# A change to a kernel

A Trainium2 kernel in raw Bass. Each change is traced through the code before it is run; then its result is given, and at the end why.

## The inputs

From the reference program:

~~~python
D_MODEL = 1024
BATCH = 1
SEQ = 256
DEPTH = 1
POOL_WINDOWS = (2, 4, 8, 16)
N_POOL_GROUPS = len(POOL_WINDOWS)
POOL_GROUP_DIM = D_MODEL // 8
POOL_WIDTH = N_POOL_GROUPS * POOL_GROUP_DIM
SSD_WIDTH = D_MODEL
SSD_HEAD_DIM = 64
SSD_HEADS = SSD_WIDTH // SSD_HEAD_DIM
SSD_GROUPS = 2
HEADS_PER_GROUP = SSD_HEADS // SSD_GROUPS
SSD_STATE = 128
SSD_CONV = 4
SSD_CHUNK = 128
CONV_DIM = SSD_WIDTH + 2 * SSD_GROUPS * SSD_STATE
MIX_WIDTH = POOL_WIDTH + SSD_WIDTH
IN_PROJ_DIM = POOL_WIDTH + SSD_WIDTH + CONV_DIM + SSD_HEADS
PEER_HEADS = 8
PEER_TOPK = 16
N_KEYS = 128
N_EXPERTS = N_KEYS * N_KEYS
D_KEY = 256
PEER_BLOCK = 128
N_MOD = 6
EPS = 1e-6
CHUNK = 64
LRU_WIDTH = D_MODEL
LRU_HEADS = 8
LRU_HEAD_DIM = LRU_WIDTH // LRU_HEADS
LRU_CONV = 4
LRU_C = 8.0
CONV_WIDTH = D_MODEL
CONV_GROUPS = 8
CONV_K = 3
N_BRANCHES = 2
IN_COLS = 2 * LRU_WIDTH + 3 * CONV_WIDTH + N_BRANCHES * D_MODEL
PEER_NKEYS = 128
PEER_N = PEER_NKEYS * PEER_NKEYS
PEER_DKEY = 256
def setup_inputs(seed=0):
    out = dict(first_inputs(seed))
    for name, value in second_inputs(seed + 1).items():
        if name != "x":
            out[name + "_2"] = value
    return out
def setup_inputs(seed=0):
    import zlib
    import numpy as np
    out = dict(_drawn_inputs(seed))
    spreads = {}
    factors = {'norm_mix': 2.856,
     'norm_ffn': 3.074,
     'pool_b': 3.633,
     'conv_b': 3.037,
     'ssd_norm': 3.465,
     'conv_a_b_2': 2.71,
     'b_a_2': 41.267,
     'b_x_2': 28.609,
     'final_g_2': 23.828,
     'd_skip': 19.202}
    for name, (base, spread) in spreads.items():
        noise = np.random.default_rng([zlib.crc32(name.encode()), seed]).standard_normal(out[name].shape)
        drawn = base * np.exp(spread * noise) if base else spread * noise
        out[name] = __import__('jax').numpy.asarray(drawn.astype(out[name].dtype))
    for name, factor in factors.items():
        out[name] = (out[name] * factor).astype(out[name].dtype)
    return out
~~~

## The kernel

This version passes the check below. Parts that the changes do not touch are left out, as marked.

~~~python
import numpy as np
import concourse.bass as bass
from concourse import mybir
from contextlib import ExitStack
P = 128
D = 1024
KC = D // P
T = 256
TT = T // P
POOL_W = (2, 4, 8, 16)
NPOOL = len(POOL_W)
UPAD = max(POOL_W)
SSD_TILES = 8
XBC_TILES = 12
HEADS = 16
HPG = 8
HD = 64
CH = 128
NCH = T // CH
TAPS = 4
# ... lines 21 to 26 left out
RING = 3
BLK = KC * P
# ... lines 29 to 33 left out
COL = {}
_at = 0
for _n, _w in _COLS:
    COL[_n] = (_at, _w)
    _at += _w
NCOL = _at
CIDENT, CONES, CMASK, CIOTA = 0, P, 2 * P, 3 * P
NCONST = 4 * P
def decoder_kernel(nc, A, out):
# ... lines 43 to 50 left out
    with ctx:
# ... lines 52 to 54 left out
        def S(name):
            if name not in sems:
                sems[name] = ctx.enter_context(nc.semaphore(name))
            return sems[name]
# ... lines 59 to 61 left out
        HC = KC // 2
        def normed(eng, tag, halves=2):
            eng.wait_ge(S("norm_done"), 2 * NORMED.index(tag) + halves)
        def split_ready(eng, tag, halves=2):
            eng.wait_ge(S("h_split"), 2 * SPLITS.index(tag) + halves)
        xT = sb("xT", [P, KC, T])
        h_hi = sb("h_hi", [P, KC, T], fp32r)
        h_lo = sb("h_lo", [P, KC, T], fp32r)
        prm = sb("prm", [P, NCOL])
        cst = sb("cst", [P, NCONST])
        ring = sb("ring", [P, RING, BLK])
# ... lines 73 to 80 left out
        mod = sb("mod", [P, 48])
        cact = sb("cact", [P, 8])
        epsc = sb("epsc", [P, 1])
        lru_s = sb("lru_s", [P, 8, 8])
        PS = [ctx.enter_context(nc.psum_tensor(f"ps{i}", [P, 512], fp32)) for i in range(8)]
        ident = cst[:, CIDENT:CIDENT + P]
# ... lines 87 to 89 left out
        def col(name, i, n=1):
            a = COL[name][0] + i
            return prm[:, a:a + n]
        def region(at, *shape):
            n = int(np.prod(shape))
            v = arena[:, at:at + n]
            if len(shape) == 2:
                return v.rearrange("p (a b) -> p a b", b=shape[1])
# ... lines 98 to 113 stand in the diff
        cbt = region(3328, 2, NCH * P)
        stT = region(3840, D)
        mixT = region(4864, NPOOL + SSD_TILES, T)
        tok = region(7936, 5, HEADS)
        seg = region(8192, 2, T)
        dec = region(8704, 2, T)
        mdec = region(9216, 2, T)
        ecs = region(9728, 2, P)
        cexp = region(9984, 2, P)
# ... lines 123 to 129 stand in the diff
        NC2 = TOPK * TOPK
        cand = region(12288, TT, PH, NC2)
        cand2 = region(16384, TT, PH, NC2)
        vv = region(20480, TT, LISTS, TOPK)
# ... lines 134 to 154 left out
        vb = region(12320, KC, T)
        cbv = region(14368, KC, TAPS_B - 1 + T)
        bb = region(20800, KC, T)
        gg = region(22848, KC, T)
# ... lines 159 to 164 stand in the diff
        first = {}
        def mark(label):
# ... lines 167 to 175 stand in the diff
        for m in range(KC):
            add("w_out", A["w_out"][m][:, 0:BLK])
            add("w_out", A["w_out"][m][:, BLK:BLK + 4 * P], 4 * P)
        PAIRS = NKEYS // 2
        TURNS = (PAIRS - AHEAD) // 2
        def peer_blocks(l):
            mark(f"wq{l}")
# ... lines 183 to 218 left out
        for _, _, _, who in blocks:
# ... lines 220 to 224 left out
        def slot(n):
            return n % RING
# ... lines 227 to 233 left out
        def wait_slot(eng, n):
            m = n - RING
            if m >= 0:
                if blocks[m][3]:
                    wait_parts(eng, m)
                else:
                    eng.wait_ge(S("block_used"), m + 1)
        def make_high(act, m, at=None):
            act.wait_ge(S(f"block_in{slot(m)}"), more_in(at) + 16 * (m // RING + 1))
            if at:
                act.wait_ge(S("block_used"), more(at) + (m - RING + 1))
            elif last_split(m) is not None:
                act.wait_ge(S("block_used"), last_split(m) + 1)
            nc.scalar.activation(ring_hi[:, part_slot(m), :], ring[:, slot(m), :],
                                 ACT.Copy).then_inc(S("high"), 1)
        def make_low(eng, ns, n, at=None):
            eng.wait_ge(S("high"), more(at) + (split_no[n] + 1))
            ns.tensor_tensor(ring_lo[:, part_slot(n), :], ring[:, slot(n), :],
                             ring_hi[:, part_slot(n), :].bitcast(fp32), ALU.subtract)\
                .then_inc(S(f"low_{blocks[n][3]}"), 1)
        def full(eng, n):
            eng.wait_ge(S(f"block_in{slot(n)}"), 16 * (n // RING + 1))
# ... lines 256 to 265 stand in the diff
            def experts(l):
                def table_load(name, i2, m, at=None):
                    if at:
                        sp.wait_ge(S(f"low_{blocks[m - RING][3]}"), more(at) + (low_no[m - RING] + 1))
                        src = A[f"{name}{l}"][ds(i2, 1), :, :].rearrange("a p n -> (a p) n")
                    else:
                        wait_slot(sp, m)
                        src = A[f"{name}{l}"][i2]
                    sp.dma_start(ring[:, slot(m), :], src).then_inc(S(f"block_in{slot(m)}"), 16)
# ... lines 275 to 282 left out
                def z_load(p, at=None):
                    if p >= 3:
                        sp.wait_ge(S(f"wf_ready{l}"), more_pairs(at) + (p - 2))
                    src = A[f"z{l}"][ds(more_pairs(at) + p, 1), :, :].rearrange("a p n -> (a p) n") if at \
                        else A[f"z{l}"][p]
                    sp.dma_start(z_back[p % 3], src).then_inc(S(f"z_in{l}_{p % 3}"), 16)
# ... lines 289 to 292 left out
                sp.wait_ge(S(f"g_ps{l}"), T // 4)
                for k in range(2):
                    sp.wait_ge(S(f"z_out{l}_{k}"), 16 * AHEAD_TOP // 2)
# ... lines 296 to 300 left out
                with sp.Fori(0, 5) as q:
                    for p in range(3, 9):
                        up_loads(p, (q, 12))
                        if p == 8:
                            for k in range(2):
                                sp.wait_ge(S(f"z_out{l}_{k}"), 16 * AHEAD // 2)
# ... lines 307 to 322 left out
                sp.wait_ge(S(f"wf_ready{l}"), AHEAD)
                sp.dma_start(xT[:, :, :], A["x_spill"]).then_inc(S(f"x_back{l}"), 16)
            n = 0
            while n < len(blocks):
                label, src, width, _ = blocks[n]
                if label == "exp":
                    l = 0 if n == first["exp0"] else 1
                    experts(l)
# ... lines 331 to 336 stand in the diff
            sp.wait_ge(S("out_done"), 16)
        @block.tensor
        def _(pe):
            mm = nc.tensor.matmul
            def norm_sum(tag, bank=4):
                for c in range(KC):
                    if c % HC == 0:
                        pe.wait_ge(S("sq_ready"), 2 * NORMS.index(tag) + c // HC + 1)
                    last = mm(PS[bank][:, 0:T], ones, sq[:, c, :], start=(c == 0), stop=(c == KC - 1))
# ... lines 346 to 353 stand in the diff
                last.then_inc(S("ada_ps"), 1)
            def product(psum, stat, move, start, stop):
                (s_hi, s_lo), (m_hi, m_lo) = stat, move
                mm(psum, s_lo, m_hi, start=start, stop=False)
                mm(psum, s_hi, m_lo, start=False, stop=False)
                return mm(psum, s_hi, m_hi, start=False, stop=stop)
            def parts(n, a, b):
                return ring_hi[:, part_slot(n), a:b], ring_lo[:, part_slot(n), a:b]
            def split_linear(n, psum, at=None, tag=None):
                wait_parts(pe, n, at)
                for c in range(KC):
                    if tag and c % HC == 0:
                        split_ready(pe, tag, c // HC + 1)
                    last = product(psum, parts(n, c * P, (c + 1) * P), (h_hi[:, c, :], h_lo[:, c, :]),
                                   c == 0, c == KC - 1)
                last.then_inc(S("block_used"), 1)
            def linear(n, psum, src, width=P, chunks=KC):
                full(pe, n)
                for c in range(chunks):
                    last = mm(psum, ring[:, slot(n), c * width:(c + 1) * width], src[:, c, :],
# ... lines 374 to 426 stand in the diff
                pe.wait_ge(S("mdec_ready"), h + 1)
                pe.wait_ge(S("cexp_ready"), h + 1)
                if j >= 2 and h % 2 == 0:
                    pe.wait_ge(S("y_evac"), j - 1)
                o = (h % 2) * HD
                dst = PS[2 + j % 2]
                mm(dst[o:o + HD, 0:CH], xdt[:, 0, h * HD:(h + 1) * HD], mdec[:, h % 2, 0:CH],
                   start=True, stop=True)
                mm(dst[o:o + HD, CH:2 * CH], xdt[:, 1, h * HD:(h + 1) * HD], mdec[:, h % 2, CH:2 * CH],
# ... lines 436 to 471 stand in the diff
                    split_linear(first[f"wq{l}"] + j, PS[j % 4][:, 0:T], tag=f"ffn{l}" if j == 0 else None)
                pe.wait_ge(S(f"q_evac{l}"), LISTS)
                for half in range(2):
                    n = first[f"keys{l}"] + half
# ... lines 476 to 483 left out
                    last.then_inc(S("block_used"), 1)
# ... lines 485 to 518 left out
                def up(m, p, at=None, start=False, stop=False):
                    pe.wait_ge(S(f"w_ready{l}"), more_pairs(at) + (p + 1))
                    for k in range(2):
# ... lines 522 to 529 left out
                        last.then_inc(S("block_used"), 1)
# ... lines 531 to 569 left out
            for s in range(SECT * KC):
                if s >= 7:
                    pe.wait_ge(S("in2_evac"), s - 6)
                if s == 3 * KC:
                    n = first["gates2"]
                    pe.wait_ge(S("xc_ready"), 1)
                    for j in range(KC):
# ... lines 577 to 584 left out
                        last.then_inc(S("block_used" if j % 4 == 3 else "gate_ps"), 1)
# ... lines 586 to 595 left out
        def _(act):
            A_ = nc.scalar.activation
            def norm_act(tag, src, sem, val, bank=4):
                act.wait_ge(S(sem), val)
                for f in range(2):
                    A_(sq[:, f * HC:(f + 1) * HC, :], src[:, f * HC:(f + 1) * HC, :], ACT.Square)\
                        .then_inc(S("sq_ready"), 1)
                act.wait_ge(S("sumsq"), NORMS.index(tag) + 1)
                A_(rstd, PS[bank][:, 0:T], ACT.Sqrt, bias=epsc[:, 0:1], scale=1.0 / D).then_inc(S("rms"), 1)
# ... lines 605 to 609 left out
            def highs(n, count, evac):
                for j in range(min(RING, count)):
                    make_high(act, n + j)
                for j in range(count):
                    if j + RING < count:
                        make_high(act, n + j + RING)
                    evac(j)
            act.wait_ge(S("prm_in"), 16)
            A_(cact[:, :], col("c", 0, 8), ACT.Silu).then_inc(S("cact_ready"), 1)
            act.wait_ge(S("eps_ready"), 1)
# ... lines 620 to 656 stand in the diff
            act.wait_ge(S("tok_ready"), 1)
            for h in range(HEADS):
                act.wait_ge(S("seg_ready"), h + 1)
# ... lines 660 to 671 stand in the diff
                split_h(f"ffn{l}", hT[:, :, :])
                def evac_q(j):
                    act.wait_ge(S("block_used"), first[f"wq{l}"] + j + 1)
                    A_(qT[:, j, :], PS[j % 4][:, 0:T], ACT.Copy).then_inc(S(f"q_evac{l}"), 1)
                highs(first[f"wq{l}"], LISTS, evac_q)
                for half in range(2):
                    act.wait_ge(S("block_used"), first[f"keys{l}"] + half + 1)
# ... lines 679 to 685 left out
                def ahead_pair(p, at=None, gate_turn=None):
# ... lines 687 to 691 left out
                    act.wait_ge(S("block_used"), more(at) + (m + 2))
                    if p >= 2:
                        act.wait_ge(S(f"z_out{l}_{p % 2}"), 8 * more_pairs(at) + 16 * (p // 2))
                    A_(wf[:, p % 2, :], PS[4 + p % 2][:, :], gelu).then_inc(S(f"act_done{l}"), 1)
# ... lines 696 to 698 left out
                    act.dma_start(dst, wf[:, p % 2, :]).then_inc(S(f"z_out{l}_{p % 2}"), 16)
# ... lines 700 to 713 left out
                for tt in range(TT):
                    act.wait_ge(S(f"gate_sub{l}"), tt + 1)
                    A_(tv[:, tt, :, :], tv[:, tt, :, :], ACT.Exp).then_inc(S(f"gate_exp{l}"), 1)
# ... lines 717 to 721 left out
                def weights_high(p, at=None, used=None):
                    act.wait_ge(S(f"wf_ready{l}"), more_pairs(at) + (p + 1))
                    if used is not None:
                        act.wait_ge(S("block_used"), more(at) + used)
                    A_(w_hi[:, p % 2, :], wf[:, p % 2, :], ACT.Copy).then_inc(S(f"w_high{l}"), 1)
# ... lines 727 to 739 left out
                def apply_gelu(m, p, at=None):
                    act.wait_ge(S("block_used"), more(at) + (m + 2))
                    A_(PS[4 + p % 2][:, :], PS[4 + p % 2][:, :], gelu).then_inc(S(f"act_done{l}"), 1)
# ... lines 743 to 768 left out
                act.wait_ge(S("block_used"), turn_block(l, TURNS - 1) + 6)
# ... lines 770 to 777 left out
            A_(lru_s[:, 1, :], col("lam", 0, 8), ACT.Abs).then_inc(S("lam_abs"), 1)
            act.wait_ge(S("lam_abs"), 1)
            A_(lru_s[:, 1, :], lru_s[:, 1, :], ACT.Exp, scale=-1.0).then_inc(S("lam_exp"), 1)
            act.wait_ge(S("lam_1pe"), 1)
            A_(lru_s[:, 3, :], lru_s[:, 2, :], ACT.Ln).then_inc(S("lam_ln"), 1)
# ... lines 783 to 787 left out
            for s in range(SECT * KC):
                sec, j = s // KC, s % KC
                if s == 3 * KC:
                    for k in range(KC):
                        if k % 4 == 3:
                            act.wait_ge(S("block_used"), first["gates2"] + k // 4 + 1)
# ... lines 794 to 802 left out
                act.wait_ge(S("block_used"), w_in2_block(s) + 1)
# ... lines 804 to 816 left out
                if s == 5 * KC:
                    act.wait_ge(S("mult_sq"), 1)
                    A_(th[:, :, :], th[:, :, :], ACT.Sqrt).then_inc(S("mult_ready"), 1)
                A_(dst, src, fn).then_inc(S("in2_evac"), 1)
# ... lines 821 to 825 left out
        def _(dve):
            v = nc.vector
            counts = {}
            def link(ins, signal="dve_chain", by=1):
                counts[signal] = counts.get(signal, 0) + by
                ins.then_inc(S(signal), by)
                dve.wait_ge(S(signal), counts[signal])
            TTn, TS, STT = v.tensor_tensor, v.tensor_scalar, v.scalar_tensor_tensor
            def norm_dve(tag, src, dst, scale, shift=None):
                dve.wait_ge(S("rms"), NORMS.index(tag) + 1)
                link(v.reciprocal(rstd, rstd))
                for f in range(2):
                    half = range(f * HC, (f + 1) * HC)
                    for c in half:
                        last = STT(dst[:, c, :], src[:, c, :], scale(c), rstd, ALU.mult, ALU.mult)
                    if shift is not None:
                        link(last)
                        for c in half:
                            last = TS(dst[:, c, :], dst[:, c, :], shift(c), None, ALU.add)
                    link(last, "norm_done")
            def split_low(tag, src):
                for f in range(2):
                    half = slice(f * HC, (f + 1) * HC)
                    dve.wait_ge(S("h_high"), 2 * SPLITS.index(tag) + f + 1)
# ... lines 850 to 868 stand in the diff
            v.memset(u_pad[:, :, 0:UPAD], 0.0)
            link(v.memset(xbc_in[:, :, 0:TAPS - 1], 0.0), "pads_ready")
# ... lines 871 to 893 stand in the diff
            def log1p(e, u, ln, tmp):
                link(TS(u, u, -1.0, None, ALU.add))
                link(TS(tmp, u, 0.0, None, ALU.is_equal))
                link(TTn(u, u, tmp, ALU.add))
                link(v.reciprocal(u, u))
                link(TTn(u, u, ln, ALU.mult))
                link(TTn(u, u, tmp, ALU.add))
                link(TTn(ln, u, e, ALU.mult))
            H16 = slice(0, HEADS)
            softplus_u(dts[H16, 1, :], dts[H16, 2, :], "dt_exp", "dt_1pe")
            dve.wait_ge(S("dt_ln"), 1)
            log1p(dts[H16, 1, :], dts[H16, 2, :], dts[H16, 3, :], dts[H16, 4, :])
            link(STT(dts[H16, 2, :], dts[H16, 0, :], 0.0, dts[H16, 3, :], ALU.max, ALU.add))
            dve.wait_ge(S("alog_exp"), 1)
            link(TS(dts[H16, 3, :], dts[H16, 2, :], lru_s[H16, 0, 0:1], -1.0, ALU.mult, ALU.mult))
            for c in range(NCH):
# ... lines 910 to 937 stand in the diff
                STT(mixT[:, NPOOL + j, :], xbc[:, j, :], col("d_skip", j), PS[2 + j % 2][:, 0:T],
                    ALU.mult, ALU.add).then_inc(S("y_evac"), 1)
            seg_head(0)
            for h in range(HEADS):
                if h + 1 < HEADS:
                    seg_head(h + 1)
                g = h // HPG
                dve.wait_ge(S("ecs_ready"), h + 1)
                if h >= 2:
                    dve.wait_ge(S("y_ps"), h - 1)
                TTn(cexp[:, h % 2, :], xbc[:, 10 + g, CH:2 * CH], ecs[:, h % 2, :], ALU.mult)\
                    .then_inc(S("cexp_ready"), 1)
                dve.wait_ge(S("dec_ready"), h + 1)
                TTn(mdec[:, h % 2, :], dec[:, h % 2, :], cbt[:, g, :], ALU.mult).then_inc(S("mdec_ready"), 1)
                if h % 2 == 1 and h >= 3:
                    y_pair(h // 2 - 1)
            y_pair(HEADS // 2 - 1)
            dve.wait_ge(S("y_evac"), HEADS // 2)
# ... lines 956 to 966 stand in the diff
            dve.wait_ge(S("w_out_evac"), KC)
            def top16(src, src2, vals, idx, rows, finish):
                for r in rows:
# ... lines 970 to 978 left out
                link(last)
                for r in rows:
                    last = v.max_index(idx(r)[:, 8:16], vals(r)[:, 8:16], src2(r))
# ... lines 982 to 987 stand in the diff
                dve.wait_ge(S(f"sc_ready{l}"), 2)
                for tt in range(TT):
                    top16(lambda r: sc[:, tt, r, :], lambda r: sc2[:, tt, r, :], lambda r: vv[:, tt, r, :],
                          lambda r: ii[:, tt, r, :], range(LISTS), "dve_chain")
                    link(v.tensor_copy(iif[:, tt, :, :], ii[:, tt, :, :]))
                    v4 = vv[:, tt, :, :].rearrange("p (h s) k -> p h s k", s=2)
                    for h in range(PH):
                        last = TTn(cand[:, tt, h, :].rearrange("p (a b) -> p a b", a=TOPK),
# ... lines 996 to 1057 left out
                def weigh_back(p, at=None):
                    in_loop = 32 * at[0] if at else 0
                    dve.wait_ge(S(f"z_in{l}_{p % 3}"), in_loop + 16 * (p // 3 + 1))
# ... lines 1061 to 1069 left out
                for k in range(2):
                    dve.wait_ge(S(f"z_out{l}_{k}"), 16 * AHEAD // 2)
# ... lines 1072 to 1182 left out
            for m in range(KC):
                if m + RING < KC:
                    make_low(dve, v, first["w_out2"] + m + RING)
                dve.wait_ge(S("block_used"), first["w_out2"] + m + 1)
                TTn(xT[:, m, :], PS[m % 4][:, 0:T], xT[:, m, :], ALU.add).then_inc(S("w_out2_evac"), 1)
            dve.wait_ge(S("w_out2_evac"), KC)
            peer(1, lambda c: col("norm2", c), None)
# ... lines 1190 to 1202 stand in the diff
            n = 0
            def link(ins):
                nonlocal n
                n += 1
                ins.then_inc(S("pool_chain"), 1)
                pool.wait_ge(S("pool_chain"), n)
# ... lines 1209 to 1221 left out
            def peer(l):
                normed(pool, f"ffn{l}")
                pool.dma_start(A["x_spill"], xT[:, :, :]).then_inc(S(f"x_out{l}"), 16)
# ... lines 1225 to 1240 left out
def kernel(**inputs):
    import concourse.bacc as bacc
    from concourse.bass_utils import run_bass_kernel_spmd
    I = {k: np.asarray(v) for k, v in inputs.items()}
    f = np.float32
    prm = {
# ... lines 1247 to 1263 left out
    inv = np.zeros((P, NPOOL, T), f)
    for g, w in enumerate(POOL_W):
        inv[:, g] = 1.0 / np.minimum(np.arange(T) + 1, w)
    w_in = I["w_in"][0]
# ... lines 1268 to 1295 left out
    feed, A = {}, {}
    for name, a in arrays.items():
        a = np.ascontiguousarray(a)
        feed[f"in_{name}"] = a
        A[name] = nc.dram_tensor(f"in_{name}", a.shape, mybir.dt.from_np(a.dtype), kind="ExternalInput").ap()
    out = nc.dram_tensor("out", (P, KC, T), mybir.dt.float32, kind="ExternalOutput").ap()
    for name, shape in (("z0", (NKEYS // 2, P, 512)), ("z1", (NKEYS // 2, P, 512)), ("x_spill", (P, KC, T))):
        A[name] = nc.dram_tensor(f"kept_{name}", shape, mybir.dt.float32, kind="Internal").ap()
# ... lines 1304 to 1307 left out
~~~

## The check

Each version is built for the chip and then run in the instruction-level simulator with its race detector on. The run must end, and the outputs must be finite and agree with the reference within bounds. A version can fail by a data race, a semaphore race, a deadlock, NaN or inf, wrong values, a read of memory that it has not written, or a refusal by the build. The simulator fills memory that was never written with NaN and refuses most reads of bytes that still belong to an earlier tile. The race detector takes semaphore waits and drains, with what follows from them, as order. Queue order serves between TensorE's matmuls and transposes, except in the row-tile case below; on another engine it does not order a compute instruction's write after an earlier compute instruction's read, whatever the distance. It also counts as data races, when nothing orders them, two engines on one PSUM bank and 32-partition quadrant, reads included; two matmuls from different row tiles of one tiling mode into one bank and quadrant; and two Pool instructions in which different Q7 cores both read or both write the same 16 partitions, the cores being counted from each operand's start partition. A wait on an engine's compute instruction covers its earlier compute instructions. Most reads of SBUF or PSUM bytes last written under another tensor's name are refused, padding included.

## Change 1, to the kernel above

~~~diff
--- before.py
+++ after.py
@@ -98,16 +98,18 @@
             if len(shape) == 3:
                 return v.rearrange("p (a b c) -> p a b c", b=shape[1], c=shape[2])
             return v
-        ada_buf = region(0, 2, KC * D)
+        ada_buf = [region(0, KC, D), region(8192, KC, D)]
+        ada_buf_late = [region(8192, KC, D), region(20480, KC, D)]
         ada_acc = region(16384, 2, D)
         sq = region(18432, KC, T)
-        rstd = region(20480, T)
-        u_pad = region(20736, NPOOL, UPAD + T)
-        zs = region(21824, KC, T)
-        xbc_in = region(23872, XBC_TILES, TAPS - 1 + T)
-        hT = region(26980, KC, T)
-        inv = region(29028, NPOOL, T)
-        dts = region(30052, 6, T)
+        xbc = region(18432, XBC_TILES, T)
+        u_pad = region(21504, NPOOL, UPAD + T)
+        zs = region(22592, KC, T)
+        xbc_in = region(24640, XBC_TILES, TAPS - 1 + T)
+        hT = region(27748, KC, T)
+        inv = region(29796, NPOOL, T)
+        dts = region(30820, 6, T)
+        rstd = region(32356, T)
         xdt = region(0, NCH, D)
         xdte = region(2048, D)
         btok = region(3072, 2, P)
@@ -123,7 +125,6 @@
         p_sum = region(10240, 2, UPAD + T)
         p_mix = region(10784, NPOOL, T)
         p_t = region(11808, NPOOL, T)
-        xbc = region(12832, XBC_TILES, T)
         qT = region(0, LISTS, T)
         sc = region(4096, TT, LISTS, NKEYS)
         sc2 = region(8192, TT, LISTS, NKEYS)
@@ -159,6 +160,7 @@
         av = region(24896, KC, T)
         th = region(16440, KC, T)
         hs = region(29100, KC, T)
+        ROW_BANKS = (0, 1, 6, 7)
         blocks = []
         def add(label, src, width=BLK, split=None):
             blocks.append((label, src, width, split))
@@ -167,9 +169,13 @@
             first[label] = len(blocks)
         AHEAD, AHEAD_TOP = 34, 18
         mark("w_in")
-        for j in range(24):
+        for j in [*range(12, 24), *range(0, 12)]:
+            if j == 0:
+                mark("w_dt")
+                add("w_in", A["w_dt"], KC * HEADS)
             add("w_in", A["w_in"][j], split="pool")
-        add("w_in", A["w_dt"], KC * HEADS)
+        def w_in_block(i):
+            return first["w_in"] + i + (i >= XBC_TILES)
         mark("pool_w")
         add("pool_w", A["pool_w"], NPOOL * P)
         mark("w_out")
@@ -256,10 +262,18 @@
         block = ctx.enter_context(nc.Block())
         @block.sync
         def _(sp):
+            ADA_Q = 4
+            def ada_load(s, k):
+                buf = (ada_buf if s < 4 else ada_buf_late)[s % 2]
+                w = KC * D // ADA_Q
+                sp.dma_start(buf.rearrange("p c n -> p (c n)")[:, k * w:(k + 1) * w],
+                             A["w_ada"][s][:, k * w:(k + 1) * w]).then_inc(S(f"ada_in{s % 2}_{k}"), 16)
             sp.dma_start(prm[:, :], A["prm"]).then_inc(S("prm_in"), 16)
             sp.dma_start(cst[:, :], A["cst"]).then_inc(S("cst_in"), 16)
             sp.dma_start(xT[:, :, :], A["xT"]).then_inc(S("x_in"), 16)
-            sp.dma_start(inv[:, :, :], A["inv"]).then_inc(S("inv_in"), 16)
+            for s in range(2):
+                for k in range(ADA_Q):
+                    ada_load(s, k)
             def load(n, src, width):
                 wait_slot(sp, n)
                 sp.dma_start(ring[:, slot(n), 0:width], src).then_inc(S(f"block_in{slot(n)}"), 16)
@@ -331,6 +345,19 @@
                     n += 4 * PAIRS
                 else:
                     load(n, src, width)
+                    i = n - first["w_in"] - RING
+                    if i == 0:
+                        sp.dma_start(inv[:, :, :], A["inv"]).then_inc(S("inv_in"), 16)
+                    if 0 <= i < 16 and i % 2 == 0:
+                        if i % 8 == 0:
+                            sp.wait_ge(S("ada_acc"), i // 8 + 1)
+                        ada_load(2 + i // 8, i // 2 % 4)
+                    if label == "w_out" and (n - first["w_out"]) % 2 == 1:
+                        i = (n - first["w_out"]) // 2
+                        if i == 0:
+                            sp.wait_ge(S("y_gated"), 1)
+                            sp.wait_ge(S("pool_out"), 1)
+                        ada_load(4 + i // 4, i % 4)
                     n += 1
             normed(sp, "fin")
             sp.dma_start(out, hT[:, :, :]).then_inc(S("out_done"), 16)
@@ -346,8 +373,6 @@
                 last.then_inc(S("sumsq"), 1)
             def ada(s):
                 pe.wait_ge(S("ada_acc"), s + 1)
-                if s == 2:
-                    pe.wait_ge(S("ada_bias"), 2)
                 for j in range(KC):
                     last = mm(PS[7][:, s * KC + j:s * KC + j + 1], ada_acc[:, s % 2, j * P:(j + 1) * P],
                               ones[:, 0:1], start=True, stop=True)
@@ -374,53 +399,65 @@
                               start=(c == 0), stop=(c == chunks - 1))
                 last.then_inc(S("block_used"), 1)
             pe.wait_ge(S("cst_in"), 16)
+            norm_sum("mix")
             ada(0)
             ada(1)
-            norm_sum("mix")
-            for j in range(24):
-                if j >= 4:
-                    pe.wait_ge(S("w_in_evac"), j - 3)
-                split_linear(first["w_in"] + j, PS[j % 4][:, 0:T], tag="mix" if j == 0 else None)
-            pe.wait_ge(S("w_in_evac"), 21)
-            linear(first["w_in"] + 24, PS[0][0:HEADS, 0:T], hT, width=HEADS)
-            for s in range(2, 6):
-                ada(s)
+            def in_product(i):
+                if i >= 3:
+                    pe.wait_ge(S("w_in_evac"), i - 2 + (i - 3 >= XBC_TILES))
+                split_linear(w_in_block(i), PS[i % 3][:, 0:T], tag="mix" if i == 0 else None)
+            for i in range(XBC_TILES):
+                in_product(i)
+                if i == 10:
+                    ada(2)
+            linear(first["w_dt"], PS[5][0:HEADS, 0:T], hT, width=HEADS)
+            for i in range(XBC_TILES, XBC_TILES + 8):
+                in_product(i)
+                if i == 18:
+                    ada(3)
             pe.wait_ge(S("acs_ready"), 1)
             pe.wait_ge(S("dte_ready"), 1)
             for i, (row, c) in enumerate([(2, 0), (2, 1), (4, 0), (4, 1), (5, 0)]):
-                last = nc.tensor.transpose(PS[4][:, i * HEADS:(i + 1) * HEADS],
+                last = nc.tensor.transpose(PS[7][:, P + i * HEADS:P + (i + 1) * HEADS],
                                            dts[0:HEADS, row, c * CH:(c + 1) * CH], ident[0:HEADS, 0:HEADS])
             last.then_inc(S("tok_ps"), 1)
             pe.wait_ge(S("xbc_ready"), 1)
-            pe.wait_ge(S("w_in_evac"), 25)
+            for g in range(2):
+                last = nc.tensor.transpose(PS[7][:, (2 + g) * P:(3 + g) * P], xbc[:, 8 + g, 0:CH], ident)
+            last.then_inc(S("btok_ps"), 1)
             for b in range(4):
                 for k in range(4):
-                    last = nc.tensor.transpose(PS[b][:, k * P:(k + 1) * P],
+                    last = nc.tensor.transpose(PS[3 + b][:, k * P:(k + 1) * P],
                                                xbc[:, (b % 2) * 4 + k, (b // 2) * CH:(b // 2 + 1) * CH], ident)
                 last.then_inc(S("xtok_ps"), 1)
-            for g in range(2):
-                last = nc.tensor.transpose(PS[5][:, g * P:(g + 1) * P], xbc[:, 8 + g, 0:CH], ident)
-            last.then_inc(S("btok_ps"), 1)
+            in_product(20)
+            pe.wait_ge(S("xdt_ready"), 1)
             for g in range(2):
                 for c in range(NCH):
                     k = g * NCH + c
-                    last = mm(PS[6][:, k * P:(k + 1) * P], xbc[:, 8 + g, c * CH:(c + 1) * CH],
+                    last = mm(PS[3][:, k * P:(k + 1) * P], xbc[:, 8 + g, c * CH:(c + 1) * CH],
                               xbc[:, 10 + g, c * CH:(c + 1) * CH], start=True, stop=True)
             last.then_inc(S("cb_ps"), 1)
+            in_product(21)
             pe.wait_ge(S("btok_ready"), 1)
             pe.wait_ge(S("xdte_ready"), 1)
-            pe.wait_ge(S("tok_ready"), 1)
             for g in range(2):
                 last = mm(PS[4 + g][:, :], btok[:, g, :], xdte[:, g * 512:(g + 1) * 512], start=True, stop=True)
             last.then_inc(S("st_ps"), 1)
+            in_product(22)
+            in_product(23)
             def head_rows(h):
-                if h >= 2:
-                    pe.wait_ge(S("ecs_ready"), h - 1)
-                mm(PS[h % 2][:, 0:T], ident[0:HEADS, h:h + 1].to_broadcast([HEADS, P]), dts[0:HEADS, 4, :],
-                   start=True, stop=True).then_inc(S("rows_ps"), 1)
+                if h >= len(ROW_BANKS):
+                    pe.wait_ge(S("ecs_ready"), h - len(ROW_BANKS) + 1)
+                mm(PS[ROW_BANKS[h % 4]][:, 0:T], ident[0:HEADS, h:h + 1].to_broadcast([HEADS, P]),
+                   dts[0:HEADS, 4, :], start=True, stop=True).then_inc(S("rows_ps"), 1)
             pe.wait_ge(S("xdt_ready"), 4)
-            head_rows(0)
-            head_rows(1)
+            pe.wait_ge(S("btok_ready"), 1)
+            pe.wait_ge(S("mod_ready"), 4)
+            pe.wait_ge(S("w_in_evac"), 25)
+            pe.wait_ge(S("cb_ready"), 1)
+            for h in range(4):
+                head_rows(h)
             pe.wait_ge(S("st_ready"), 1)
             for h in range(HEADS):
                 g, j = h // HPG, h // 2
@@ -436,36 +473,42 @@
                    start=True, stop=False)
                 mm(dst[o:o + HD, CH:2 * CH], stT[:, h * HD:(h + 1) * HD], cexp[:, h % 2, :],
                    start=False, stop=True).then_inc(S("y_ps"), 1)
-                if h + 2 < HEADS:
-                    head_rows(h + 2)
+                if h + 4 < HEADS:
+                    head_rows(h + 4)
             n = first["pool_w"]
             full(pe, n)
             pe.wait_ge(S("pmix_ready"), 1)
             pe.wait_ge(S("st_ready"), 1)
             for g in range(NPOOL):
-                last = mm(PS[6 + g // 2][:, (g % 2) * T:(g % 2 + 1) * T], ring[:, slot(n), g * P:(g + 1) * P],
+                last = mm(PS[4 + g // 2][:, (g % 2) * T:(g % 2 + 1) * T], ring[:, slot(n), g * P:(g + 1) * P],
                           p_mix[:, g, :], start=True, stop=True)
             last.then_inc(S("block_used"), 1)
-            norm_sum("ssd")
-            normed(pe, "ssd")
+            norm_sum("ssd", bank=6)
             pe.wait_ge(S("pool_out"), 1)
-            pe.wait_ge(S("y_evac"), 8)
             for m in range(KC):
                 n = first["w_out"] + 2 * m
                 if m >= 4:
                     pe.wait_ge(S("w_out_evac"), m - 3)
                 full(pe, n)
                 for c in range(KC):
+                    if m == 0 and c == NPOOL:
+                        normed(pe, "ssd", 1)
                     last = mm(PS[m % 4][:, 0:T], ring[:, slot(n), c * P:(c + 1) * P], mixT[:, c, :],
                               start=(c == 0), stop=False)
                 last.then_inc(S("block_used"), 1)
                 full(pe, n + 1)
+                if m == 0:
+                    normed(pe, "ssd")
                 for c in range(4):
                     last = mm(PS[m % 4][:, 0:T], ring[:, slot(n + 1), c * P:(c + 1) * P], mixT[:, KC + c, :],
                               start=False, stop=(c == 3))
                 last.then_inc(S("block_used"), 1)
+                if m == 5:
+                    ada(4)
             def peer(l):
                 norm_sum(f"ffn{l}")
+                if l == 0:
+                    ada(5)
                 for j in range(LISTS):
                     if j >= 4:
                         pe.wait_ge(S(f"q_evac{l}"), j - 3)
@@ -620,37 +663,50 @@
             norm_act("mix", xT[:, :, :], "x_in", 16)
             act.wait_ge(S("pads_ready"), 1)
             split_h("mix", hT[:, :, :])
-            def evac_in(j):
-                act.wait_ge(S("block_used"), first["w_in"] + j + 1)
-                src = PS[j % 4][:, 0:T]
-                if j < 4:
-                    A_(u_pad[:, j, UPAD:], src, ACT.Copy).then_inc(S("w_in_evac"), 1)
-                elif j < 12:
-                    A_(zs[:, j - 4, :], src, ACT.Silu).then_inc(S("w_in_evac"), 1)
+            def evac_in(i):
+                act.wait_ge(S("block_used"), w_in_block(i) + 1)
+                src = PS[i % 3][:, 0:T]
+                if i < 12:
+                    A_(xbc_in[:, i, TAPS - 1:], src, ACT.Copy).then_inc(S("w_in_evac"), 1)
+                elif i < 16:
+                    A_(u_pad[:, i - 12, UPAD:], src, ACT.Copy).then_inc(S("w_in_evac"), 1)
                 else:
-                    A_(xbc_in[:, j - 12, TAPS - 1:], src, ACT.Copy).then_inc(S("w_in_evac"), 1)
-            highs(first["w_in"], 24, evac_in)
-            act.wait_ge(S("block_used"), first["w_in"] + 25)
-            A_(dts[0:HEADS, 0, :], PS[0][0:HEADS, 0:T], ACT.Identity,
-               bias=prm[0:HEADS, COL["dt_bias"][0]:COL["dt_bias"][0] + 1]).then_inc(S("w_in_evac"), 1)
-            act.wait_ge(S("w_in_evac"), 25)
-            A_(dts[0:HEADS, 1, :], dts[0:HEADS, 0, :], ACT.Abs).then_inc(S("dt_abs"), 1)
-            act.wait_ge(S("dt_abs"), 1)
-            A_(dts[0:HEADS, 1, :], dts[0:HEADS, 1, :], ACT.Exp, scale=-1.0).then_inc(S("dt_exp"), 1)
-            A_(lru_s[0:HEADS, 0, 0:1], prm[0:HEADS, COL["a_log"][0]:COL["a_log"][0] + 1], ACT.Exp)\
-                .then_inc(S("alog_exp"), 1)
-            act.wait_ge(S("dt_1pe"), 1)
-            A_(dts[0:HEADS, 3, :], dts[0:HEADS, 2, :], ACT.Ln).then_inc(S("dt_ln"), 1)
-            act.wait_ge(S("acs_ready"), 1)
-            A_(dts[0:HEADS, 5, 0:CH], dts[0:HEADS, 4, 0:CH], ACT.Exp, scale=-1.0,
-               bias=dts[0:HEADS, 4, CH - 1:CH]).then_inc(S("dte_ready"), 1)
-            act.wait_ge(S("conv_ready"), 1)
-            A_(xbc[:, :, :], xbc[:, :, :], ACT.Silu).then_inc(S("xbc_ready"), 1)
-            act.wait_ge(S("btok_ps"), 1)
-            A_(btok[:, :, :], PS[5][:, 0:2 * P].rearrange("p (g n) -> p g n", g=2), ACT.Copy)\
-                .then_inc(S("btok_ready"), 1)
-            act.wait_ge(S("cb_ps"), 1)
-            A_(cbt[:, :, :], PS[6][:, :].rearrange("p (g n) -> p g n", g=2), ACT.Copy).then_inc(S("cb_ready"), 1)
+                    A_(zs[:, i - 16, :], src, ACT.Silu).then_inc(S("w_in_evac"), 1)
+                if i == 11:
+                    act.wait_ge(S("block_used"), first["w_dt"] + 1)
+                    A_(dts[0:HEADS, 0, :], PS[5][0:HEADS, 0:T], ACT.Identity,
+                       bias=prm[0:HEADS, COL["dt_bias"][0]:COL["dt_bias"][0] + 1]).then_inc(S("w_in_evac"), 1)
+                    act.wait_ge(S("w_in_evac"), 13)
+                    A_(dts[0:HEADS, 1, :], dts[0:HEADS, 0, :], ACT.Abs).then_inc(S("dt_abs"), 1)
+                    act.wait_ge(S("dt_abs"), 1)
+                    A_(dts[0:HEADS, 1, :], dts[0:HEADS, 1, :], ACT.Exp, scale=-1.0).then_inc(S("dt_exp"), 1)
+                    A_(lru_s[0:HEADS, 0, 0:1], prm[0:HEADS, COL["a_log"][0]:COL["a_log"][0] + 1], ACT.Exp)\
+                        .then_inc(S("alog_exp"), 1)
+                if i == 14:
+                    act.wait_ge(S("dt_1pe"), 1)
+                    A_(dts[0:HEADS, 3, :], dts[0:HEADS, 2, :], ACT.Ln).then_inc(S("dt_ln"), 1)
+                if i == 16:
+                    act.wait_ge(S("conv_ready"), 1)
+                    A_(xbc[:, :, :], xbc[:, :, :], ACT.Silu).then_inc(S("xbc_ready"), 1)
+                if i == 17:
+                    act.wait_ge(S("acs_ready"), 1)
+                    A_(dts[0:HEADS, 5, 0:CH], dts[0:HEADS, 4, 0:CH], ACT.Exp, scale=-1.0,
+                       bias=dts[0:HEADS, 4, CH - 1:CH]).then_inc(S("dte_ready"), 1)
+                if i == 20:
+                    act.wait_ge(S("btok_ps"), 1)
+                    act.wait_ge(S("tok_ready"), 1)
+                    A_(btok[:, :, :], PS[7][:, 2 * P:4 * P].rearrange("p (g n) -> p g n", g=2), ACT.Copy)\
+                        .then_inc(S("btok_ready"), 1)
+            for i in range(RING):
+                make_high(act, w_in_block(i))
+            for i in range(24):
+                if i + RING < 24:
+                    make_high(act, w_in_block(i + RING))
+                evac_in(i)
+                if i == 21:
+                    act.wait_ge(S("cb_ps"), 1)
+                    A_(cbt[:, :, :], PS[3][:, :].rearrange("p (g n) -> p g n", g=2), ACT.Copy)\
+                        .then_inc(S("cb_ready"), 1)
             act.wait_ge(S("st_ps"), 1)
             A_(stT[:, 0:512], PS[4][:, :], ACT.Copy)
             A_(stT[:, 512:1024], PS[5][:, :], ACT.Copy).then_inc(S("st_ready"), 1)
@@ -660,12 +716,12 @@
                 if h >= 2:
                     act.wait_ge(S("cexp_ready"), h - 1)
                     act.wait_ge(S("mdec_ready"), h - 1)
-                A_(ecs[:, h % 2, :], PS[h % 2][:, CH:2 * CH], ACT.Exp).then_inc(S("ecs_ready"), 1)
+                A_(ecs[:, h % 2, :], PS[ROW_BANKS[h % 4]][:, CH:2 * CH], ACT.Exp).then_inc(S("ecs_ready"), 1)
                 for c in range(NCH):
                     last = A_(dec[:, h % 2, c * CH:(c + 1) * CH], seg[:, h % 2, c * CH:(c + 1) * CH], ACT.Exp,
                               bias=tok[:, 2 + c, h:h + 1])
                 last.then_inc(S("dec_ready"), 1)
-            norm_act("ssd", mixT[:, NPOOL:, :], "y_gated", 1)
+            norm_act("ssd", mixT[:, NPOOL:, :], "y_gated", 1, bank=6)
             def peer(l, x_sem, x_val):
                 gelu = ACT.Gelu if l == 0 else ACT.Gelu_apprx_tanh
                 norm_act(f"ffn{l}", xT[:, :, :], x_sem, x_val)
@@ -850,19 +906,24 @@
                     link(TTn(h_lo[:, half, :], src[:, half, :], h_hi[:, half, :].bitcast(fp32), ALU.subtract),
                          "h_split")
             def ada(s):
-                dve.wait_ge(S(f"ada_in{s % 2}"), 16 * (s // 2 + 1))
-                if s >= 2:
+                for k in range(4):
+                    ada_piece(s, k)
+            def ada_piece(s, k):
+                if k == 0 and s >= 2:
                     dve.wait_ge(S("ada_ps"), s - 1)
-                w = ada_buf[:, s % 2, :].rearrange("p (c n) -> p c n", c=KC)
+                dve.wait_ge(S(f"ada_in{s % 2}_{k}"), 16 * (s // 2 + 1))
+                w = (ada_buf if s < 4 else ada_buf_late)[s % 2]
                 acc = ada_acc[:, s % 2, :]
-                link(TS(acc, w[:, 0, :], cact[:, 0:1], None, ALU.mult))
-                for c in range(1, KC):
-                    link(STT(acc, w[:, c, :], cact[:, c:c + 1], acc, ALU.mult, ALU.add),
-                         "ada_acc" if c == KC - 1 else "dve_chain")
+                for c in (2 * k, 2 * k + 1):
+                    if c == 0:
+                        link(TS(acc, w[:, 0, :], cact[:, 0:1], None, ALU.mult))
+                    else:
+                        link(STT(acc, w[:, c, :], cact[:, c:c + 1], acc, ALU.mult, ALU.add),
+                             "ada_acc" if c == KC - 1 else "dve_chain")
             def ada_out(s):
-                dve.wait_ge(S("ada_ps"), 2 if s < 2 else 6)
+                dve.wait_ge(S("ada_ps"), s + 1)
                 m = mod[:, s * KC:(s + 1) * KC]
-                link(TTn(m, PS[7][:, s * KC:(s + 1) * KC], col("b_ada", s * KC, KC), ALU.add), "ada_bias")
+                link(TTn(m, PS[7][:, s * KC:(s + 1) * KC], col("b_ada", s * KC, KC), ALU.add), "mod_ready")
                 if s in (1, 4):
                     link(STT(m, m, 1.0, col("norm_mix" if s == 1 else "norm_ffn", 0, KC), ALU.add, ALU.mult))
             link(v.memset(epsc[:, :], EPS), "eps_ready")
@@ -871,23 +932,32 @@
             dve.wait_ge(S("prm_in"), 16)
             dve.wait_ge(S("cact_ready"), 1)
             ada(0)
+            dve.wait_ge(S("rms"), 1)
+            link(v.reciprocal(rstd, rstd))
+            link(TTn(hT[:, :, :], xT[:, :, :], rstd[:, None, :].to_broadcast([P, KC, T]), ALU.mult))
             ada(1)
             ada_out(0)
             ada_out(1)
-            norm_dve("mix", xT[:, :, :], hT[:, :, :], lambda c: mod[:, KC + c:KC + c + 1], lambda c: mod[:, c:c + 1])
+            for f in range(2):
+                for c in range(f * HC, (f + 1) * HC):
+                    last = TS(hT[:, c, :], hT[:, c, :], mod[:, KC + c:KC + c + 1], mod[:, c:c + 1],
+                              ALU.mult, ALU.add)
+                link(last, "norm_done")
             split_low("mix", hT[:, :, :])
-            for s in range(2, 6):
-                ada(s)
-            link(v.memset(p_sum[:, :, 0:UPAD], 0.0), "ada_free")
-            dve.wait_ge(S("w_in_evac"), 24)
-            for j in range(XBC_TILES):
-                last = TS(xbc[:, j, :], xbc_in[:, j, 0:T], col("conv_w", j), col("conv_b", j), ALU.mult, ALU.add)
-            link(last)
-            for k in range(1, TAPS):
-                for j in range(XBC_TILES):
-                    last = STT(xbc[:, j, :], xbc_in[:, j, k:k + T], col("conv_w", k * XBC_TILES + j), xbc[:, j, :],
-                               ALU.mult, ALU.add)
-                link(last, "conv_ready" if k == TAPS - 1 else "dve_chain")
+            def conv_tile(j):
+                link(TS(xbc[:, j, :], xbc_in[:, j, 0:T], col("conv_w", j), col("conv_b", j), ALU.mult, ALU.add))
+                for k in range(1, TAPS):
+                    link(STT(xbc[:, j, :], xbc_in[:, j, k:k + T], col("conv_w", k * XBC_TILES + j), xbc[:, j, :],
+                             ALU.mult, ALU.add), "conv_ready" if (j, k) == (XBC_TILES - 1, TAPS - 1) else "dve_chain")
+            for k in range(4):
+                ada_piece(2, k)
+                if k:
+                    for j in (2 * k - 2, 2 * k - 1):
+                        dve.wait_ge(S("w_in_evac"), j + 1)
+                        conv_tile(j)
+            for j in range(6, XBC_TILES):
+                dve.wait_ge(S("w_in_evac"), j + 1)
+                conv_tile(j)
             def softplus_u(e, u, sem_in, sem_out):
                 dve.wait_ge(S(sem_in), 1)
                 link(TS(u, e, 1.0, None, ALU.add), sem_out)
@@ -910,28 +980,32 @@
                 last = v.tensor_tensor_scan(dts[H16, 4, c * CH:(c + 1) * CH], cst[H16, CONES:CONES + CH],
                                             dts[H16, 3, c * CH:(c + 1) * CH], 0.0, ALU.mult, ALU.add)
             link(last, "acs_ready")
+            ada(3)
+            link(v.memset(p_sum[:, :, 0:UPAD], 0.0), "ada_free")
             dve.wait_ge(S("tok_ps"), 1)
-            v.tensor_copy(tok[:, 0:2, :], PS[4][:, 0:2 * HEADS].rearrange("p (a h) -> p a h", a=2))
-            TS(tok[:, 2:4, :], PS[4][:, 2 * HEADS:4 * HEADS].rearrange("p (a h) -> p a h", a=2), -1.0, None, ALU.mult)
-            link(v.tensor_copy(tok[:, 4, :], PS[4][:, 4 * HEADS:5 * HEADS]), "tok_ready")
+            tok_ps = PS[7][:, P:P + 5 * HEADS]
+            v.tensor_copy(tok[:, 0:2, :], tok_ps[:, 0:2 * HEADS].rearrange("p (a h) -> p a h", a=2))
+            TS(tok[:, 2:4, :], tok_ps[:, 2 * HEADS:4 * HEADS].rearrange("p (a h) -> p a h", a=2), -1.0, None, ALU.mult)
+            link(v.tensor_copy(tok[:, 4, :], tok_ps[:, 4 * HEADS:5 * HEADS]), "tok_ready")
             for b in range(4):
                 c, hf = b // 2, b % 2
                 dve.wait_ge(S("xtok_ps"), b + 1)
                 last = TTn(xdt[:, c, hf * 512:(hf + 1) * 512].rearrange("p (h d) -> p h d", d=HD),
-                           PS[b][:, :].rearrange("p (h d) -> p h d", d=HD),
+                           PS[3 + b][:, :].rearrange("p (h d) -> p h d", d=HD),
                            tok[:, c, hf * HPG:(hf + 1) * HPG][:, :, None].to_broadcast([P, HPG, HD]), ALU.mult)
                 link(last, "xdt_ready")
             link(TTn(xdte.rearrange("p (h d) -> p h d", d=HD), xdt[:, 0, :].rearrange("p (h d) -> p h d", d=HD),
                      tok[:, 4, :][:, :, None].to_broadcast([P, HEADS, HD]), ALU.mult), "xdte_ready")
+            dve.wait_ge(S("btok_ready"), 1)
+            ada_out(2)
+            ada_out(3)
             dve.wait_ge(S("cb_ready"), 1)
-            for s in range(2, 6):
-                ada_out(s)
             def seg_head(h):
                 dve.wait_ge(S("rows_ps"), h + 1)
                 if h >= 2:
                     dve.wait_ge(S("dec_ready"), h - 1)
                 TTn(seg[:, h % 2, :].rearrange("p (c l) -> p c l", c=NCH),
-                    PS[h % 2][:, 0:T].rearrange("p (c l) -> p c l", c=NCH),
+                    PS[ROW_BANKS[h % 4]][:, 0:T].rearrange("p (c l) -> p c l", c=NCH),
                     mask[:, None, :].to_broadcast([P, NCH, CH]), ALU.add).then_inc(S("seg_ready"), 1)
             def y_pair(j):
                 dve.wait_ge(S("y_ps"), 2 * j + 2)
@@ -956,11 +1030,14 @@
             link(TTn(mixT[:, NPOOL:, :], mixT[:, NPOOL:, :], zs[:, :, :], ALU.mult), "y_gated")
             dve.wait_ge(S("block_used"), first["pool_w"] + 1)
             for g in range(NPOOL):
-                last = TS(mixT[:, g, :], PS[6 + g // 2][:, (g % 2) * T:(g % 2 + 1) * T], col("pool_b", g),
+                last = TS(mixT[:, g, :], PS[4 + g // 2][:, (g % 2) * T:(g % 2 + 1) * T], col("pool_b", g),
                           col("pool_scale", g), ALU.add, ALU.mult)
             last.then_inc(S("pool_out"), 1)
             norm_dve("ssd", mixT[:, NPOOL:, :], mixT[:, NPOOL:, :], lambda c: col("ssd_norm", c))
             for m in range(KC):
+                ada_piece(4 + m // 4, m % 4)
+                if m == 7:
+                    ada_out(4)
                 dve.wait_ge(S("block_used"), first["w_out"] + 2 * m + 2)
                 STT(xT[:, m, :], PS[m % 4][:, 0:T], mod[:, 2 * KC + m:2 * KC + m + 1], xT[:, m, :],
                     ALU.mult, ALU.add).then_inc(S("w_out_evac"), 1)
@@ -982,6 +1059,8 @@
                 link(last, finish)
             def peer(l, scale, shift):
                 norm_dve(f"ffn{l}", xT[:, :, :], hT[:, :, :], scale, shift)
+                if l == 0:
+                    ada_out(5)
                 split_low(f"ffn{l}", hT[:, :, :])
                 for j in range(LISTS):
                     make_low(dve, v, first[f"wq{l}"] + j)
@@ -1190,13 +1269,9 @@
             norm_dve("fin", xT[:, :, :], hT[:, :, :], lambda c: col("final", c))
         @block.gpsimd
         def _(pool):
-            for s in range(6):
-                if s >= 2:
-                    pool.wait_ge(S("ada_acc"), s - 1)
-                pool.dma_start(ada_buf[:, s % 2, :], A["w_ada"][s]).then_inc(S(f"ada_in{s % 2}"), 16)
-            for j in range(24):
-                make_low(pool, nc.gpsimd, first["w_in"] + j)
-            pool.wait_ge(S("w_in_evac"), 4)
+            for i in range(24):
+                make_low(pool, nc.gpsimd, w_in_block(i))
+            pool.wait_ge(S("w_in_evac"), 17)
             pool.wait_ge(S("ada_free"), 1)
             pool.wait_ge(S("inv_in"), 16)
             g_ = nc.gpsimd
~~~

### Trace

1. Hunks in order.
- Regions: `ada_buf` becomes two views plus `ada_buf_late`; `xbc` moves to 18432; `u_pad`, `zs`, `xbc_in`, `hT`, `inv`, `dts`, `rstd` move.
- `ROW_BANKS = (0, 1, 6, 7)`. Block list: tiles 12..23 first, then `w_dt`, then 0..11; `w_in_block(i)`.
- sync: slab loads in quarters on `ada_in{0,1}_{k}`; `inv` load later; slabs 4 and 5 during `w_out`.
- tensor: `ada_bias` wait gone; `norm_sum("mix")` first; `in_product` on banks 0..2; `w_dt` on bank 5; tok and btok transposes into bank 7; xtok into 3..6; cb in 3; rows in four banks; pool product in 4/5; ssd norm in 6; `ada(4)`, `ada(5)` late.
- scalar: `evac_in` renumbered, with the dt, conv and btok work interleaved.
- vector: `ada_piece`; `ada_out` waits `s + 1`; `mod_ready`; conv per tile; later reads renumbered.
- gpsimd: slab loads removed; `w_in_evac` 17.

2. Space. `xbc` 18432..21504, `u_pad` ..22592, `zs` ..24640, `xbc_in` ..27748, `hT` ..29796, `inv` ..30820, `dts` ..32356, `rstd` ..32612. These do not overlap each other. The arena declaration is left out, so its bound cannot be tested; the old printed end was 31588. Nothing can be concluded there.

3. Does `sq` (18432..20480) clash with `xbc`? For "mix", PE reads `sq` before `sumsq`; the vector engine passes `rms` before the conv. For "ssd", the scalar engine writes `sq` after `y_gated`, which follows every `y_pair` read of `xbc[:, 0..7]`, and the PE transposes were covered by `xtok_ps`. This closes. `hs` (29100) now overlaps `hT`'s tail. The split of `hT` has readers on scalar and vector, and `split_low` waits `h_high`; the exact layer-2 lines for `hs` are left out.

4. Blocks and slots. i = 0..11 are blocks 0..11, `w_dt` is 12, i = 12..23 are 13..24. Block 15 (i = 14) goes to slot 0 after `block_used` 13. The scalar engine meets `make_high` of block 15 at loop 11, having evacuated 0..10. PE needs `w_in_evac` 9 for `in_product(11)`, then `ada(2)` needs `ada_acc` 3, then `w_dt` runs. The vector engine reaches `ada_acc` 3 after conv tiles 0..3, needing `w_in_evac` 4, and slab 2's last quarter, issued after load n = 9. No cycle.

5. Bank reuse counts. `in_product(14)` waits 12, which is i = 11's evacuation. `in_product(15)` waits 15 - 2 + 1 = 14: twelve tiles, `w_dt` at 13, i = 12 at 14. `in_product(23)` waits 22, which is i = 20. Right. `u_pad` is complete at count 17, which is the Pool wait.

6. Later cycles. Scalar i = 14 waits `dt_1pe`, after twelve conv tiles needing count 12. i = 16 waits `conv_ready`; i = 17 waits `acs_ready`. PE's `ada(3)` after i = 18 needs `ada_acc` 4, and the vector engine's `ada(3)` needs loads up to n = 17, all reachable. At i = 20 scalar waits `btok_ps` and `tok_ready`, both issued before PE needs `btok_ready`. At i = 21, `cb_ps` needs only `xdt_ready` 1. No deadlock is found.

7. Slab buffers. Slab 2 is issued after `ada_acc` 1, slab 3 after 2. Each quarter has its own semaphore with thresholds 16, 32, 48, and no two loads on one semaphore are in flight together. Slab 4 (8192..16384) and slab 5 (20480..28672) go out after `y_gated` and `pool_out`, when `seg`, `dec`, `p_mix`, `u_pad`, `zs` and `xbc_in` are dead. `btok` inside slab 2's area is written after `tok_ready`, which follows `ada(3)`. This closes.

8. Bank 7 at the first two slabs. Vector order is `ada(0)`, reciprocal, `hT` product, `ada(1)`, `ada_out(0)`. PE order is `ada(0)`, then `ada(1)`, which waits `ada_acc` 2 and writes `PS[7][:, 8:16]`. `ada_out` now has `dve.wait_ge(S("ada_ps"), s + 1)`; for s = 0 that is 1, met when PE finished `ada(0)`. Does anything else hold the vector read behind PE's `ada(1)`? In `ada_piece`, `ada_ps` is waited only for `s >= 2`. The final `link` of `ada(1)` raises `ada_acc` to 2 and waits on that same semaphore. From that moment PE may write columns 8..15 while the vector engine reads `PS[7][:, 0:8]`. Nor does PE wait for the read: `mod_ready` is waited by PE only before `head_rows`. The old line waited for 2 here. Bank 7, all four quadrants, two engines, no order in either direction. The Trainium skill's PSUM page says any two engines on one bank and quadrant collide even at disjoint columns. The check counts it as a data race.

9. Bank 7 at the tok transposes. PE writes columns 128..207, raises `tok_ps`, waits `xbc_ready` (raised at scalar i = 16) and transposes into `PS[7][:, 2*P:4*P]`. The vector engine waits `tok_ps` 1 and reads `tok_ps = PS[7][:, P:P + 5*HEADS]` three times before `tok_ready`. PE's btok transposes wait for neither `tok_ready` nor anything after those reads, and the vector engine does not wait `btok_ps`. The scalar read is guarded by both `btok_ps` and `tok_ready`, but the PE write against the vector reads is not. A second unordered pair in bank 7; formerly these were banks 4 and 5.

10. Remaining bank 7 uses. `ada_out(2)` and `ada_out(3)` come after `btok_ready`, so after the btok transposes and scalar's read; `ada(3)` preceded them on PE. `head_rows` waits `mod_ready` 4. `ada(4)` is after `pool_out`, past the last row read; `ada_out(4)` at m = 7 precedes PE's `ada(5)`, through `w_out_evac` and the next norm. These close.

11. Other banks. Row h + 4 waits `ecs_ready` h + 1, and `ecs_ready` for the head follows scalar's `seg_ready` wait, so both readers are covered. The pool product in 4/5 waits `st_ready`. The ssd norm in bank 6 waits `sq_ready`, hence `y_gated`. cb in bank 3 waits `xdt_ready` 1; st in 4/5 waits `xdte_ready`. These close. However, both the scalar and vector engines read one row bank: `ecs` follows `seg_ready`, so they are ordered.

12. Weighing. The first fault met is step 8: `ada_out(0)` reads bank 7 with no order against PE's `ada(1)`, released by the immediately preceding vector instruction. The lack of order exists on every schedule. Step 9 repeats the fault later. The unseen arena bound is the only rival, and the printed lines do not decide it. The forecast is a data race on PSUM bank 7.

Verdict before the run: it fails with a data race (chance of passing: 4 in 100).

### Result

The version failed with a data race.

~~~text
PsumBankConflict: PSUM bank conflict (core 0): DVE READ(ps7) and the earlier PE WRITE(ps7) both use PSUM bank 7, partitions 0-31, and nothing orders them: the earlier instruction is PE instruction #24 and engine DVE is only synchronized with PE instructions through #16.
Prior Instruction I-1592 :  PE Matmult out=[dt.float32@ps7_set+15:[[512, 128], [1, 1]]] in=[dt.float32@cst_set+128:[[512, 128], [1, 1]], dt.float32@arena_set+18304:[[32768, 128], [1, 128]]] start_tensor_calc=True stop_tensor_calc=True tile_size=(128, 128) tile_position=(0, 0)  update:S[ada_ps]++1
Current Instruction I-14291 : DVE TensorTensor wait:S[ada_ps]>=1 out=[dt.float32@mod_set:[[48, 128], [1, 8]]] in=[dt.float32@ps7_set:[[512, 128], [1, 8]], dt.float32@prm_set+8:[[278, 128], [1, 8]]] op=AluOpType.add  update:S[mod_ready]++1
~~~

## Trying a fix

Step 8 found this: DVE TensorTensor, released by ada_ps>=1, reads ps7 columns 0..7, synchronized through PE #16, while #24 is the Matmult of `ada(1)`. The first pair must wait for 2. Step 9's unguarded transposes into bank 7 need `tok_ready` on PE.

~~~diff
--- before.py
+++ after.py
@@ -423,4 +423,5 @@
             last.then_inc(S("tok_ps"), 1)
             pe.wait_ge(S("xbc_ready"), 1)
+            pe.wait_ge(S("tok_ready"), 1)
             for g in range(2):
                 last = nc.tensor.transpose(PS[7][:, (2 + g) * P:(3 + g) * P], xbc[:, 8 + g, 0:CH], ident)
@@ -922,5 +923,5 @@
                              "ada_acc" if c == KC - 1 else "dve_chain")
             def ada_out(s):
-                dve.wait_ge(S("ada_ps"), s + 1)
+                dve.wait_ge(S("ada_ps"), max(s + 1, 2))
                 m = mod[:, s * KC:(s + 1) * KC]
                 link(TTn(m, PS[7][:, s * KC:(s + 1) * KC], col("b_ada", s * KC, KC), ALU.add), "mod_ready")
~~~

Both `ada_out(0)` and `ada_out(1)` now follow all sixteen first matmuls, and the btok transposes follow the three token reads. Neither wait closes a cycle: `ada(1)` needs only `ada_acc` 2, and `tok_ready` needs `ada(3)` and `tok_ps`, both already passed by PE. The message shows an arena row of 32768, above `rstd`'s end 32612. The remaining risk is a left-out region that overlaps the moved `hT` or `rstd`, or another hidden order. Chance of passing: 77 in 100.

The patched version passed the check.

The run confirms that the patched version passes the check; it was not run on a chip. The patch cures the fault and keeps the change. The threshold gives up only the overlap that raced. The `tok_ready` wait closes step 9's pair but also holds back the xtok transposes queued behind it, into banks 3 to 6, which do not need it. No run tested that wait alone. `ada_out(1)` already waited 2, so only `ada_out(0)` moves.

## Why change 1 failed

The check, and the Trainium skill's page on PSUM, order two engines per bank and quadrant, not per address, so disjoint columns do not help. Before the change, `2 if s < 2 else 6` held both first reads until `ada(1)` had finished.

A chip can be harmed if the accesses coincide: the skill reports `PSUM_COLLISION`, and mostly wrong data for colliding readers. Whether they would coincide here is not run.

The trace in hindsight. The forecast was right, and step 8 decided it.

Step 4 is false in its order: "PE needs `w_in_evac` 9 for `in_product(11)`, then `ada(2)`". The loop calls `ada(2)` when `i == 10`, before `in_product(11)`. `in_product(10)` needs 8. `ada(2)` then needs `ada_acc` 3, which needs `w_in_evac` 4 and slab 2's last quarter, so no cycle still holds.

Step 2's open bound is settled by the message: the arena row is 32768 and the last printed region ends at 32612.

Step 9's second fault was not reached in the failing run. The patched version closes it by holding the tensor engine's write until the three reads are done. The `hs` overlap in step 3 rested on left-out lines; the patched version passed with that layout unchanged.

To carry over. When a change loosens a semaphore threshold or packs more results into one PSUM bank, list every access, read or write, that another engine may make to that bank and quadrant, even to other columns, and check that each pair of accesses from two engines is ordered one way or the other.
